# A change to a kernel

A Trainium2 kernel in Tile. Each change is traced through the code before it is run; then its result is given, and at the end why.

## The inputs

From the reference program:

~~~python
D_MODEL = 1024
BATCH = 1
SEQ = 256
DEPTH = 1
D_INNER = D_MODEL
M_WIDTH = D_INNER // 2
M_HEADS = 4
M_HEAD_DIM = M_WIDTH // M_HEADS
H_WIDTH = D_INNER - M_WIDTH
H_GROUPS = 8
HYENA_ORDER = 2
N_DIR = 2
CHUNK = 128
FILTER_EMB = 33
FILTER_HIDDEN = 64
N_SIN = 3
DECAY_TARGET = 1e-2
FAST_DECAY_PCT = 0.3
SLOW_DECAY_PCT = 1.5
D_FF = 4 * D_MODEL
N_GATE = 2 * N_DIR * M_HEADS
EPS = 1e-6
OFF_MQ = 0
OFF_MK = OFF_MQ + M_WIDTH
OFF_HV = OFF_MK + M_WIDTH
OFF_HX1 = OFF_HV + H_WIDTH
OFF_HX2 = OFF_HX1 + H_WIDTH
N_CONV = OFF_HX2 + H_WIDTH
OFF_MV = N_CONV
OFF_MO = OFF_MV + M_WIDTH
OFF_GATE = OFF_MO + M_WIDTH
N_IN = OFF_GATE + N_GATE
MIX_WIDTH = D_MODEL
ATTN_WIDTH = MIX_WIDTH // 2
POOL_WIDTH = MIX_WIDTH - ATTN_WIDTH
N_HEADS = 8
HEAD_DIM = ATTN_WIDTH // N_HEADS
DILATED_BRANCHES = ((128, 1), (512, 4), (2048, 16))
MAX_SPAN = 2048
Q_BLOCK = 128
POOL_WINDOWS = (2, 4, 8, 16)
POOL_GROUP = POOL_WIDTH // len(POOL_WINDOWS)
PEER_HEADS = 8
PEER_NKEYS = 128
N_MOD = 6
def setup_inputs(seed=0):
    out = dict(first_inputs(seed))
    for name, value in second_inputs(seed + 1).items():
        if name != "x":
            out[name + "_2"] = value
    return out
def setup_inputs(seed=0):
    import zlib
    import numpy as np
    out = dict(_drawn_inputs(seed))
    spreads = {}
    factors = {'b_ada_2': 7.25, 'norm1_g_2': 7.321, 'pool_scale_2': 5.168, 'norm2_g_2': 4.818}
    for name, (base, spread) in spreads.items():
        noise = np.random.default_rng([zlib.crc32(name.encode()), seed]).standard_normal(out[name].shape)
        drawn = base * np.exp(spread * noise) if base else spread * noise
        out[name] = __import__('jax').numpy.asarray(drawn.astype(out[name].dtype))
    for name, factor in factors.items():
        out[name] = (out[name] * factor).astype(out[name].dtype)
    return out
~~~

## The kernel

This version passes the check below. Parts that the changes do not touch are left out, as marked.

~~~python
import math
from contextlib import ExitStack
import numpy as np
import concourse.bass as bass
import concourse.tile as tile
from concourse import mybir
F32 = mybir.dt.float32
# ... lines 8 to 13 stand in the diff
S = 256
D = 1024
# ... lines 16 to 21 stand in the diff
        at = 0
        for name, n in (("mix_pre", 8), ("mlp_pre", 8), ("cw0", 20), ("cw1", 20), ("cw2", 20), ("cb", 20),
                        ("ynorm", 8), ("pool_scale", 4), ("c", 8), ("gate_b", 2), ("freq", 3), ("fb", 3),
                        ("norm1", 8)):
            _COLS[name] = (at, at + n)
            at += n
        _COLS["all"] = (0, at)
# ... lines 29 to 33 left out
NKEEP = 384
def kernel_body(tc, A, out):
    nc = tc.nc
    V, SC, G, PE = nc.vector, nc.scalar, nc.gpsimd, nc.tensor
    PS = bass.MemoryType.PSUM
    base, at = {}, 0
    for name, n in CHUNKS:
        base[name] = at
        at += n
    colmap = _cols_layout()
    cmap, at = {}, 0
    for name, n in CONST:
        cmap[name] = (at, at + n)
        at += n
# ... lines 48 to 59 stand in the diff
        nc.sync.dma_start(cols, A["cols"])
        cst = res.tile([128, NKEEP], F32, name="cst")
        nc.sync.dma_start(cst, A["cst"][:, :NKEEP])
        dft = []
        def col(name, i):
            a, _ = colmap[name]
            return cols[:, a + i:a + i + 1]
        def const(name):
            a, b = cmap[name]
            return cst[:, a:b] if b <= NKEEP else dft[0][:, a - NKEEP:b - NKEEP]
        ident = const("ident")
        ones = res.tile([128, 128], F32, name="ones")
# ... lines 72 to 95 left out
        def transposed(src, hi, lo, scale):
            for k in range(8):
                if k % 2 == 0:
                    p = bank()
                q = p[:, (k % 2) * 256:(k % 2) * 256 + 256]
                for t in range(2):
                    PE.transpose(q[:, t * 128:t * 128 + 128], src[t][:, k * 128:k * 128 + 128], ident)
                s, b = scale(k)
                if b is None:
                    if s is None:
                        SC.copy(hi[:, k, :], q)
                        V.tensor_sub(lo[:, k, :], q, hi[:, k, :].bitcast(F32))
                    else:
                        SC.activation(hi[:, k, :], q, AF.Copy, scale=s)
                        V.scalar_tensor_tensor(lo[:, k, :], q, s, hi[:, k, :].bitcast(F32), op0=OP.mult,
                                               op1=OP.subtract)
                else:
                    f = tiny.tile([128, 256], F32, name="tr_f")
                    V.tensor_scalar(f, q, s, b, op0=OP.mult, op1=OP.add)
                    SC.copy(hi[:, k, :], f)
                    V.tensor_sub(lo[:, k, :], f, hi[:, k, :].bitcast(F32))
        def bcast(name, parts=128, pool=res):
            a = A[name]
            n = a.shape[-1]
            t = pool.tile([parts, n], F32, name="bc_" + name)
# ... lines 121 to 148 stand in the diff
            dft.append(p1.tile([128, NCONST - NKEEP], F32, name="dft"))
            nc.sync.dma_start(dft[0], A["cst"][:, NKEEP:])
            wgate = raw.tile([128, 2048], F32, name="raw")
            nc.sync.dma_start(wgate, A["wg"])
            hn = [p1.tile([128, 8, 256], F32R, name="act_" + n) for n in ("hi", "lo")]
            xs = [p1.tile([128, D], F32, name=f"xs{t}") for t in range(2)]
# ... lines 155 to 159 left out
            with ExitStack() as fs:
                p0 = fs.enter_context(tc.tile_pool(name="p0", bufs=1))
# ... lines 162 to 169 left out
                for i in range(3):
# ... lines 171 to 174 left out
                    kk = p0.tile([64, 256], F32, name="kk")
# ... lines 176 to 186 left out
                for o in range(2):
# ... lines 188 to 203 left out
                    for k in range(2):
                        for nm_, m, src in (("c", "cosf", ev), ("s", "sinf", od)):
                            p = bank()
                            for t in range(2):
                                PE.matmul(p, const(m)[:, t * 256 + k * 128:t * 256 + k * 128 + 128], src[o][t],
                                          start=t == 0, stop=t == 1)
# ... lines 210 to 221 stand in the diff
            SC.activation(ab, ab, AF.Ln, bias=1.0)
            V.scalar_tensor_tensor(gf, gf, 0.0, ab, op0=OP.min, op1=OP.subtract)
            bc, cm = (p1.tile([128, 256], F32, name=n) for n in ("bcum", "cmax"))
            V.memset(bc, 0.0)
            V.memset(cm, 0.0)
            V.tensor_tensor_scan(bc[0:4], gf[0:4], gf[0:4], 0.0, op0=OP.add, op1=OP.bypass)
            V.tensor_tensor_scan(bc[32:36, ::-1], gf[32:36, ::-1], gf[32:36, ::-1], 0.0, op0=OP.add, op1=OP.bypass)
# ... lines 229 to 236 left out
            for st in range(2):
                PE.transpose(p[:, st * 128:st * 128 + 128], av[:, st * 128:st * 128 + 128], ident)
                PE.transpose(p[:, 256 + st * 128:384 + st * 128], nm[:, st * 128:st * 128 + 128], ident)
            aT = p1.tile([128, 2, 36], F32, name="aT")
            enm = p1.tile([128, 2, 36], F32, name="enm")
            pv = p.rearrange("p (a s r) -> p a s r", a=2, s=2)
            V.tensor_copy(aT, pv[:, 0, :, :36])
            SC.activation(enm, pv[:, 1, :, :36], AF.Exp)
# ... lines 245 to 255 stand in the diff
                                           op1=OP.add)
                    V.scalar_tensor_tensor(cv[i][:, :255], p[:, 1:], col("cw2", i), cv[i][:, :255], op0=OP.mult,
                                           op1=OP.add)
                    if i < 8:
                        SC.activation(cv[i], cv[i], AF.Silu)
                        continue
                    g, c = divmod(i - 8, 4)
                    q = bank()
                    for t in range(2):
                        if (g, t) not in tok:
                            tok[g, t] = pb.tile([128, 512], F32, name=f"tok{g}{t}")
                        PE.transpose(q[:, t * 128:t * 128 + 128], cv[i][:, t * 128:t * 128 + 128], ident)
                        SC.copy(tok[g, t][:, c * 128:c * 128 + 128], q[:, t * 128:t * 128 + 128])
# ... lines 269 to 281 stand in the diff
                conv_chunk(j)
            mv = [pb.tile([128, 512], F32, name=f"mv{t}") for t in range(2)]
            mo = [pb.tile([128, 512], F32, name=f"mo{t}") for t in range(2)]
            tok_major("mv", lambda t, p: SC.copy(mv[t], p))
            tok_major("mo", lambda t, p: SC.activation(mo[t], p, AF.Sigmoid))
            psw = {}
            for h in range(4):
                sp = bank()
# ... lines 290 to 292 left out
                for d in range(2):
                    r = h + 32 * d
                    e = bank()
                    sel = ident[:, r:r + 1].to_broadcast([128, 128])
# ... lines 297 to 311 left out
            for t in range(2):
# ... lines 313 to 326 left out
                for d in range(2):
# ... lines 328 to 334 left out
                    for h in range(4):
                        hs = slice(h * 128, h * 128 + 128)
# ... lines 337 to 343 left out
                for h in range(4):
                    hs = slice(h * 128, h * 128 + 128)
# ... lines 346 to 355 left out
            for o in range(2):
                zs = []
                for k in range(2):
# ... lines 359 to 364 left out
                    zc, zn, tmp = (s1.tile([128, 512], F32, name=n) for n in ("zc", "zn", "tmp"))
# ... lines 366 to 368 left out
                    tmp = s1.tile([128, 512], F32, name="tmp")
# ... lines 370 to 384 left out
            for t in range(2):
                sq = s1.tile([128, 512], F32, name="tmp")
                SC.activation(sq, z[t], AF.Square)
                ss = s1.tile([128, 8], F32, name="hss")
                V.tensor_reduce(ss, sq.rearrange("p (g c) -> p g c", g=8), axis=AX.X, op=OP.add)
                rs = s1.tile([128, 8], F32, name="hrs")
                rsqrt(rs, ss, 8, 1.0 / 64)
                V.tensor_mul(yy[t][:, 512:].rearrange("p (h c) -> p h c", h=8),
                             z[t].rearrange("p (h c) -> p h c", h=8), rs[:, :, None].to_broadcast([128, 8, 64]))
            yt = [p1.tile([128, 8, 256], F32R, name="act_" + n) for n in ("hi", "lo")]
            transposed(yy, yt[0], yt[1], lambda k: (col("ynorm", k), None))
# ... lines 396 to 409 stand in the diff
                    r = row_rstd(acc[t], scr[t])
                    for n in range(2):
                        s = slice(n * 512, n * 512 + 512)
                        V.scalar_tensor_tensor(scr[t][:, s], acc[t][n], r, gain[:, s], op0=OP.mult, op1=OP.mult)
# ... lines 414 to 420 stand in the diff
        SC.activation(silc, cols[:, colmap["c"][0]:colmap["c"][1]], AF.Silu)
        mod = pc_.tile([128, 6 * D], F32, name="mod")
        G.memset(mod, 0.0)
        nc.sync.dma_start(mod[0:1, :], A["b_ada"])
        def ada(i):
            k, third = divmod(i, 3)
            r = load("ada", i)
# ... lines 428 to 430 left out
        with ExitStack() as b2:
            p2 = b2.enter_context(tc.tile_pool(name="p2", bufs=1))
            s2 = b2.enter_context(tc.tile_pool(name="s2", bufs=2))
            xs = [p2.tile([128, D], F32, name=f"xs{t}") for t in range(2)]
            hn = [p2.tile([128, 8, 256], F32R, name="act_" + n) for n in ("hi", "lo")]
            for t in range(2):
                r = row_rstd(x[t], xs[t])
                V.tensor_scalar(xs[t], x[t], r, None, op0=OP.mult)
            transposed(xs, hn[0], hn[1], lambda k: (col("mlp_pre", k), None))
# ... lines 440 to 450 stand in the diff
                    hh = s2.tile([128, 256], F32R, name=f"hh{u}")
                    hl = s2.tile([128, 256], F32R, name=f"hl{u}")
# ... lines 453 to 465 stand in the diff
                    ai += 1
# ... lines 467 to 493 stand in the diff
            dbias = p3.tile([128, 8, 384], F32, name="dbias")
            nc.sync.dma_start(dbias, A["dbias"])
# ... lines 496 to 503 stand in the diff
                r = row_rstd(x[t], xs[t])
                V.tensor_scalar(xs[t], x[t], r, None, op0=OP.mult)
# ... lines 506 to 535 stand in the diff
                    for lev in range(g + 1):
                        sh = 1 << lev
                        nx = s3.tile([128, 256], F32, name="win")
                        SC.copy(nx[:, :sh], cur[:, :sh])
# ... lines 540 to 549 left out
            for t in range(2):
                n = 128 * (t + 1)
                ts = slice(t * 128, t * 128 + 128)
                for hp in range(4):
                    po = bank()
                    for u in range(2):
                        h = 2 * hp + u
                        us = slice(64 * u, 64 * u + 64)
                        sp = bank()
# ... lines 559 to 564 left out
                        SC.activation(sc[:, :n], sc[:, :n], AF.Exp, scale=0.125, bias=mx[:, 1:2],
                                      accum_out=mx[:, 2:3])
# ... lines 567 to 570 left out
                        pT = s3.tile([128, 256], F32, name="pT")
                        SC.copy(pT[:, :n], sp[:, 256:256 + n])
                        for st in range(t + 1):
                            PE.matmul(po[us, :128], va[st][:, h * 64:h * 64 + 64], pT[:, st * 128:st * 128 + 128],
                                      start=st == 0, stop=st == t)
                    SC.copy(mt[0][:, hp, ts], po[:, :128])
# ... lines 577 to 691 stand in the diff
def _constants():
    f = np.float32
    k = np.arange(256)
    ang = 2 * np.pi * (k[None, :] + 0.5) * k[:, None] / 512.0
    c, s = np.cos(ang), np.sin(ang)
    fwd = lambda m: m.reshape(2, 128, 256).transpose(1, 0, 2).reshape(128, 512)
    i = np.arange(128)
    le = i[:, None] <= i[None, :]
    parts = {
        "ident": np.eye(128), "cosf": fwd(c), "sinf": fwd(s), "cosi": fwd(c.T / 256.0), "sini": fwd(s.T / 256.0),
        "maskf": np.where(le, 0.0, NEG), "maskb": np.where(le.T, 0.0, NEG),
        "iota16": np.broadcast_to(np.tile(np.arange(16), 16), (128, 256)),
# ... lines 704 to 720 left out
    bias = np.where(ok, np.log(np.where(ok, cnt, 1.0)), 0.0)[None] - np.array(
        [2.0 ** (-(h + 1)) for h in range(8)])[:, None, None] * dl[None]
    bias = np.where(ok[None], bias * 8.0, NEG).astype(f)
    dbias = np.concatenate([bias[:, :128, :128], bias[:, 128:, :]], axis=2).transpose(1, 0, 2)
    return cst, window, zt, icnt, np.ascontiguousarray(dbias)
def kernel(**inputs):
    import concourse.bacc as _bacc
    from concourse.bass_utils import run_bass_kernel_spmd as _run
    I = {k: np.asarray(v) for k, v in inputs.items()}
# ... lines 730 to 770 left out
    w1p = np.zeros((64, 64), f)
    w1p[:33] = I["filt_w1"]
    hyf = np.concatenate([zt, w1p, I["filt_w2"], I["filt_w3"], I["filt_w4"]], axis=1)
    arrays = {
        "x": I["x"].reshape(2, 128, 1024), "cols": cols, "cst": cst, "ws": ws, "wg": wg, "hyf": hyf,
        "window": window, "filt_bias": I["filt_bias"].reshape(1, 1024), "b_ada": I["b_ada_2"],
# ... lines 777 to 783 stand in the diff
    args = {k: nc.dram_tensor("in_" + k, v.shape, mybir.dt.from_np(v.dtype), kind="ExternalInput").ap()
            for k, v in arrays.items()}
    out = nc.dram_tensor("out_0_dram", (1, 256, 1024), F32, kind="ExternalOutput").ap()
# ... lines 787 to 790 left out
~~~

## The check

Each version is built for the chip and then run in the instruction-level simulator with its race detector on. The run must end, and the outputs must be finite and agree with the reference within bounds. A version can fail by a data race, a semaphore race, a deadlock, NaN or inf, wrong values, a read of memory that it has not written, or a refusal by the build. The simulator fills memory that was never written with NaN and refuses most reads of bytes that still belong to an earlier tile. Tile gives a tile its slot at its first write; tiles of one tag take their slots in the order in which the code first writes them, while other ready work may be reordered; a deadlock over slots is found when the kernel is built.

## Change 1, to the kernel above

~~~diff
--- before.py
+++ after.py
@@ -8,6 +8,7 @@
 F32R = mybir.dt.float32r
 I32 = mybir.dt.int32
 U32 = mybir.dt.uint32
+BF = mybir.dt.bfloat16
 AF = mybir.ActivationFunctionType
 OP = mybir.AluOpType
 AX = mybir.AxisListType
@@ -16,6 +17,10 @@
 EPS = 1e-6
 MAGIC = 12582912.0
 NEG = -1e30
+ND = 192
+NG = 256 - ND
+NBLK = 128
+LEAD = 80
 _COLS = {}
 def _cols_layout():
     if not _COLS:
@@ -48,12 +53,15 @@
     NCONST = at
     with ExitStack() as top:
         res = top.enter_context(tc.tile_pool(name="res", bufs=1))
+        htp = top.enter_context(tc.tile_pool(name="htp", bufs=1))
         tiny = top.enter_context(tc.tile_pool(name="tiny", bufs=2))
+        xstack = ExitStack()
+        xp = xstack.enter_context(tc.tile_pool(name="xp", bufs=1))
         ptr = top.enter_context(tc.tile_pool(name="ptr", bufs=4, space=PS))
         pacc = top.enter_context(tc.tile_pool(name="pacc", bufs=1, space=PS))
         def bank():
             return ptr.tile([128, 512], F32, name="bank")
-        x = [res.tile([128, D], F32, name=f"x{t}") for t in range(2)]
+        x = [xp.tile([128, D], F32, name=f"x{t}") for t in range(2)]
         for t in range(2):
             nc.sync.dma_start(x[t], A["x"][t])
         cols = res.tile([128, colmap["all"][1]], F32, name="cols")
@@ -121,28 +129,39 @@
             nc.sync.dma_start(t, bass.AP(tensor=a.tensor, offset=a.offset, ap=[[0, parts], [1, n]]))
             return t
         streams = ExitStack()
-        raw = streams.enter_context(tc.tile_pool(name="raw", bufs=5, side="right"))
-        whl = streams.enter_context(tc.tile_pool(name="whl", bufs=2, side="right"))
+        raw = streams.enter_context(tc.tile_pool(name="raw", bufs=3, side="right"))
+        whl = streams.enter_context(tc.tile_pool(name="whl", bufs=3, side="right"))
         def load(name, i):
             r = raw.tile([128, 2048], F32, name="raw")
             nc.sync.dma_start(r, A["ws"][base[name] + i])
             return r
-        def split(r, n=2048):
-            h = whl.tile([128, 2048], F32R, name="whi")
-            l = whl.tile([128, 2048], F32R, name="wlo")
-            for j in range(0, n, 1024):
-                SC.copy(h[:, j:j + 1024], r[:, j:j + 1024])
-                V.tensor_sub(l[:, j:j + 1024], r[:, j:j + 1024], h[:, j:j + 1024].bitcast(F32))
+        def split(r, half, eng=V):
+            h = whl.tile([128, 1024], F32R, name="whi")
+            l = whl.tile([128, 1024], F32R, name="wlo")
+            src = r[:, half * 1024:half * 1024 + 1024]
+            SC.copy(h, src)
+            eng.tensor_sub(l, src, h.bitcast(F32))
             return h, l
+        def chunk(r):
+            hs = [split(r, 0), split(r, 1)]
+            def at(c, n):
+                h, l = hs[c // 1024]
+                c %= 1024
+                return h[:, c:c + n], l[:, c:c + n]
+            return at
         def mm3(o, lh, ll, rh, rl, start, stop):
             PE.matmul(o, ll, rh, start=start, stop=False)
             PE.matmul(o, lh, rl, start=False, stop=False)
             PE.matmul(o, lh, rh, start=False, stop=stop)
-        def chan_major(o, w, off, act):
-            h, l = w
-            for k in range(8):
-                s = slice(k * 256 + off, k * 256 + off + 128)
-                mm3(o, h[:, s], l[:, s], act[0][:, k, :], act[1][:, k, :], k == 0, k == 7)
+        def chan_pair(w, act, n=256):
+            ps, c = [bank(), bank()], 0
+            for hi, lo in act:
+                m = hi.shape[-1]
+                for k in range(8):
+                    for u in range(2):
+                        mm3(ps[u][:, c:c + m], *w(k * 256 + u * 128, 128), hi[:, k, :], lo[:, k, :], k == 0, k == 7)
+                c += m
+            return [p[:, :256] for p in ps]
         with ExitStack() as b1:
             p1 = b1.enter_context(tc.tile_pool(name="p1", bufs=1))
             s1 = b1.enter_context(tc.tile_pool(name="s1", bufs=2))
@@ -210,12 +229,10 @@
                             spec[o, k, nm_] = p1.tile([128, 512], F32, name=f"sp{o}{k}{nm_}")
                             SC.copy(spec[o, k, nm_], p)
             pb = b1.enter_context(tc.tile_pool(name="pb", bufs=1))
-            wgs = split(wgate)
+            wgs = chunk(wgate)
             gi, gf = (p1.tile([128, 256], F32, name="g" + n) for n in "if")
-            for j, dst in enumerate((gi, gf)):
-                p = bank()
-                chan_major(p[:, :256], wgs, j * 128, hn)
-                SC.activation(dst, p[:, :256], AF.Identity, bias=col("gate_b", j))
+            for j, (dst, p) in enumerate(zip((gi, gf), chan_pair(wgs, [hn]))):
+                SC.activation(dst, p, AF.Identity, bias=col("gate_b", j))
             ab = s1.tile([128, 256], F32, name="ab")
             V.scalar_tensor_tensor(ab, gf, -1.0, gf, op0=OP.mult, op1=OP.max)
             SC.activation(ab, ab, AF.Exp, scale=-1.0)
@@ -245,11 +262,9 @@
             cv = {}
             tok = {}
             def conv_chunk(j):
-                w = split(load("conv", j))
-                for u in range(2):
+                w = chunk(load("conv", j))
+                for u, p in enumerate(chan_pair(w, [hn])):
                     i = 2 * j + u
-                    p = bank()[:, :256]
-                    chan_major(p, w, u * 128, hn)
                     cv[i] = pb.tile([128, 256], F32, name=f"cv{i}") if i < 8 else s1.tile([128, 256], F32, name="cvh")
                     SC.activation(cv[i], p, AF.Identity, scale=col("cw1", i), bias=col("cb", i))
                     V.scalar_tensor_tensor(cv[i][:, 1:], p[:, :255], col("cw0", i), cv[i][:, 1:], op0=OP.mult,
@@ -269,13 +284,13 @@
             def tok_major(name, evac):
                 ps = [pacc.tile([128, 512], F32, name=f"acc{t}") for t in range(2)]
                 for c in range(2):
-                    h, l = split(load(name, c))
+                    w = chunk(load(name, c))
                     for kk in range(4):
                         k = 4 * c + kk
                         for t in range(2):
                             s = slice(t * 128, t * 128 + 128)
-                            w = slice(kk * 512, kk * 512 + 512)
-                            mm3(ps[t], hn[0][:, k, s], hn[1][:, k, s], h[:, w], l[:, w], k == 0, k == 7)
+                            ww = w(kk * 512, 512)
+                            mm3(ps[t], hn[0][:, k, s], hn[1][:, k, s], *ww, k == 0, k == 7)
                 for t in range(2):
                     evac(t, ps[t])
             for j in range(4):
@@ -396,14 +411,14 @@
             def out_proj(name, act):
                 acc = [[pacc.tile([128, 512], F32, name=f"acc{2 * t + n}") for n in range(2)] for t in range(2)]
                 for c in range(4):
-                    h, l = split(load(name, c))
+                    w = chunk(load(name, c))
                     for kk in range(2):
                         k = 2 * c + kk
                         for t in range(2):
                             s = slice(t * 128, t * 128 + 128)
                             for n in range(2):
-                                w = slice(kk * 1024 + n * 512, kk * 1024 + n * 512 + 512)
-                                mm3(acc[t][n], act[0][:, k, s], act[1][:, k, s], h[:, w], l[:, w], k == 0, k == 7)
+                                ww = w(kk * 1024 + n * 512, 512)
+                                mm3(acc[t][n], act[0][:, k, s], act[1][:, k, s], *ww, k == 0, k == 7)
                 return acc
             def add_normed(acc, gain, scr):
                 for t in range(2):
@@ -414,7 +429,8 @@
                     V.tensor_add(x[t], x[t], scr[t])
             xs = [p1.tile([128, D], F32, name=f"xs{t}") for t in range(2)]
             add_normed(out_proj("wout", yt), bcast("norm_mix_post", pool=p1), xs)
-        late = top.enter_context(tc.tile_pool(name="late", bufs=1))
+        rstack = ExitStack()
+        rowp = rstack.enter_context(tc.tile_pool(name="rowp", bufs=1))
         cond = ExitStack()
         pc_ = cond.enter_context(tc.tile_pool(name="pc", bufs=1))
         silc = pc_.tile([128, 8], F32, name="silc")
@@ -440,11 +456,9 @@
             acc = [[pacc.tile([128, 512], F32, name=f"acc{2 * t + n}") for n in range(2)] for t in range(2)]
             ai = 0
             for c in range(16):
-                w1 = split(load("w1", c))
+                w1 = chunk(load("w1", c))
                 hs = []
-                for u in range(2):
-                    p = bank()[:, :256]
-                    chan_major(p, w1, u * 128, hn)
+                for u, p in enumerate(chan_pair(w1, [hn])):
                     rl = s2.tile([128, 256], F32, name="relu")
                     SC.activation(rl, p, AF.Relu)
                     V.scalar_tensor_tensor(rl, p, 0.0, rl, op0=OP.max, op1=OP.mult)
@@ -453,13 +467,13 @@
                     SC.copy(hh, rl)
                     V.tensor_sub(hl, rl, hh.bitcast(F32))
                     hs.append((hh, hl))
-                h, l = split(load("w2", c))
+                w = chunk(load("w2", c))
                 for kk in range(2):
                     for t in range(2):
                         s = slice(t * 128, t * 128 + 128)
                         for n in range(2):
-                            w = slice(kk * 1024 + n * 512, kk * 1024 + n * 512 + 512)
-                            mm3(acc[t][n], hs[kk][0][:, s], hs[kk][1][:, s], h[:, w], l[:, w],
+                            ww = w(kk * 1024 + n * 512, 512)
+                            mm3(acc[t][n], hs[kk][0][:, s], hs[kk][1][:, s], *ww,
                                 c == 0 and kk == 0, c == 15 and kk == 1)
                 while ai < 24 and ai < (c + 1) * 1.6:
                     ada(ai)
@@ -467,27 +481,30 @@
             add_normed(acc, bcast("norm_mlp_post", pool=p2), xs)
         rows = {}
         def mod_row(i, name):
-            t = late.tile([128, D], F32, name="row_" + name)
+            t = rowp.tile([128, D], F32, name="row_" + name)
             for n in range(2):
                 p = bank()
                 PE.matmul(p, ones, mod[:, i * D + n * 512:i * D + n * 512 + 512], start=True, stop=True)
                 SC.copy(t[:, n * 512:n * 512 + 512], p)
             rows[name] = t
-        mcol = late.tile([128, 16], F32, name="mcol")
+        mcol = res.tile([128, 24], F32, name="mcol")
         p = bank()
-        for i in range(16):
-            PE.matmul(p[:, i:i + 1], mod[:, i * 128:i * 128 + 128], ones[:, 0:1], start=True, stop=True)
+        for i in range(24):
+            c = (i if i < 16 else 24 + i) * 128
+            PE.matmul(p[:, i:i + 1], mod[:, c:c + 128], ones[:, 0:1], start=True, stop=True)
+        V.tensor_copy(mcol[:, 16:24], p[:, 16:24])
         V.tensor_copy(mcol[:, 0:8], p[:, 0:8])
         V.scalar_tensor_tensor(mcol[:, 8:16], p[:, 8:16], 1.0, cols[:, colmap["norm1"][0]:colmap["norm1"][1]],
                                op0=OP.add, op1=OP.mult)
-        for i, name in ((2, "g1"), (3, "sh2"), (4, "sc2"), (5, "g2")):
+        for i, name in ((2, "g1"), (3, "sh2"), (4, "sc2")):
             mod_row(i, name)
         norm2 = bcast("norm2_g", pool=pc_)
         V.scalar_tensor_tensor(rows["sc2"], rows["sc2"], 1.0, norm2, op0=OP.add, op1=OP.mult)
         cond.close()
-        h2 = [late.tile([128, D], F32, name=f"h2_{t}") for t in range(2)]
-        eid = [late.tile([128, 128], I32, name=f"eid{t}") for t in range(2)]
-        gate = [late.tile([128, 128], F32, name=f"gate{t}") for t in range(2)]
+        hTd = [htp.tile([128, 8, ND], F32R, name="hTd_" + n) for n in ("hi", "lo")]
+        hTg = [htp.tile([128, 8, NG], F32R, name="hTg_" + n) for n in ("hi", "lo")]
+        h2dup = htp.tile([128, D], F32, name="h2dup")
+        xkeep = [tc.dram_tile([128, D], F32, name=f"xkeep{t}") for t in range(2)]
         with ExitStack() as b3:
             p3 = b3.enter_context(tc.tile_pool(name="p3", bufs=1))
             s3 = b3.enter_context(tc.tile_pool(name="s3", bufs=2))
@@ -496,8 +513,7 @@
             icnt = bcast("icnt", pool=p3)
             poolw = p3.tile([128, 4, 128], F32, name="poolw")
             nc.sync.dma_start(poolw, A["pool_w"])
-            skT = p3.tile([128, 2, 128], F32, name="skT")
-            nc.sync.dma_start(skT, A["subkeys"])
+            h2 = [p3.tile([128, D], F32, name=f"h2_{t}") for t in range(2)]
             xs = h2
             hn = [p3.tile([128, 8, 256], F32R, name="act_" + n) for n in ("hi", "lo")]
             for t in range(2):
@@ -506,30 +522,26 @@
             transposed(xs, hn[0], hn[1], lambda k: (mcol[:, 8 + k:9 + k], mcol[:, k:k + 1]))
             qk = [p3.tile([128, 256], F32, name=f"qk{i}") for i in range(8)]
             for j in range(4):
-                w = split(load("qkvu", j))
-                for u in range(2):
-                    p = bank()[:, :256]
-                    chan_major(p, w, u * 128, hn)
+                w = chunk(load("qkvu", j))
+                for u, p in enumerate(chan_pair(w, [hn])):
                     SC.copy(qk[2 * j + u], p)
             va = [p3.tile([128, 512], F32, name=f"va{t}") for t in range(2)]
             ps = [pacc.tile([128, 512], F32, name=f"acc{t}") for t in range(2)]
             for c in range(2):
-                h, l = split(load("qkvu", 4 + c))
+                w = chunk(load("qkvu", 4 + c))
                 for kk in range(4):
                     k = 4 * c + kk
                     for t in range(2):
                         s = slice(t * 128, t * 128 + 128)
-                        w = slice(kk * 512, kk * 512 + 512)
-                        mm3(ps[t], hn[0][:, k, s], hn[1][:, k, s], h[:, w], l[:, w], k == 0, k == 7)
+                        ww = w(kk * 512, 512)
+                        mm3(ps[t], hn[0][:, k, s], hn[1][:, k, s], *ww, k == 0, k == 7)
             for t in range(2):
                 SC.copy(va[t], ps[t])
             mt = [p3.tile([128, 8, 256], F32R, name="mt_" + n) for n in ("hi", "lo")]
             for j in range(2):
-                w = split(load("qkvu", 6 + j))
-                for u in range(2):
+                w = chunk(load("qkvu", 6 + j))
+                for u, p in enumerate(chan_pair(w, [hn])):
                     g = 2 * j + u
-                    p = bank()[:, :256]
-                    chan_major(p, w, u * 128, hn)
                     uu = s3.tile([128, 256], F32, name="uu")
                     SC.copy(uu, p)
                     cur = uu
@@ -577,115 +589,279 @@
                     V.tensor_sub(mt[1][:, hp, ts], po[:, :128], mt[0][:, hp, ts].bitcast(F32))
             acc = [[pacc.tile([128, 512], F32, name=f"acc{2 * t + n}") for n in range(2)] for t in range(2)]
             for c in range(4):
-                h, l = split(load("wout2", c))
+                w = chunk(load("wout2", c))
                 for kk in range(2):
                     k = 2 * c + kk
                     for t in range(2):
                         s = slice(t * 128, t * 128 + 128)
                         for n in range(2):
-                            w = slice(kk * 1024 + n * 512, kk * 1024 + n * 512 + 512)
-                            mm3(acc[t][n], mt[0][:, k, s], mt[1][:, k, s], h[:, w], l[:, w], k == 0, k == 7)
+                            ww = w(kk * 1024 + n * 512, 512)
+                            mm3(acc[t][n], mt[0][:, k, s], mt[1][:, k, s], *ww, k == 0, k == 7)
             for t in range(2):
                 for n in range(2):
                     s = slice(n * 512, n * 512 + 512)
                     V.tensor_mul(xs[t][:, s], acc[t][n], rows["g1"][:, s])
                 V.tensor_add(x[t], x[t], xs[t])
+                nc.scalar.dma_start(xkeep[t], x[t])
                 r = row_rstd(x[t], xs[t])
                 V.scalar_tensor_tensor(h2[t], x[t], r, rows["sc2"], op0=OP.mult, op1=OP.mult)
                 V.tensor_add(h2[t], h2[t], rows["sh2"])
-            ht = [p3.tile([128, 8, 256], F32R, name="act_" + n) for n in ("hi", "lo")]
-            transposed(h2, ht[0], ht[1], lambda k: (None, None))
-            scores = [p3.tile([128, 16, 128], F32, name=f"scores{t}") for t in range(2)]
+            for k in range(8):
+                p = bank()
+                for t in range(2):
+                    PE.transpose(p[:, t * 128:t * 128 + 128], h2[t][:, k * 128:k * 128 + 128], ident)
+                for (hi, lo), q in ((hTd, p[:, :ND]), (hTg, p[:, ND:256])):
+                    SC.copy(hi[:, k, :], q)
+                    V.tensor_sub(lo[:, k, :], q, hi[:, k, :].bitcast(F32))
+            for a in (0, 64):
+                V.tensor_copy(h2dup[a:a + 64], h2[1][64:128])
+        rstack.close()
+        xstack.close()
+        with ExitStack() as b4:
+            lp = b4.enter_context(tc.tile_pool(name="lp", bufs=1))
+            wk = b4.enter_context(tc.tile_pool(name="wk", bufs=2))
+            tl = lp.tile([128, LEAD, ND], F32, name="tl")
+            th = lp.tile([128, NBLK - LEAD, ND], F32, name="th")
+            IT, JT = (lp.tile([128, ND], BF, name=n) for n in ("IT", "JT"))
+            GP = lp.tile([128, 3, ND], BF, name="GP")
+            gidx = lp.tile([128, NG], I32, name="gidx")
+            gG, aG, wG = (lp.tile([128, NG], F32, name=n) for n in ("gG", "aG", "wG"))
+            ident2 = lp.tile([128, NG], F32, name="ident2")
+            V.tensor_add(ident2, ident[:, 0:64], ident[:, 64:128])
+            iotaj = lp.tile([128, 128, 4], BF, name="iotaj")
+            G.iota(iotaj, pattern=[[1, 128], [0, 4]], base=0, channel_multiplier=0,
+                   allow_small_or_imprecise_dtypes=True)
+            tks = ExitStack()
+            tk = tks.enter_context(tc.tile_pool(name="tk", bufs=1, side="right"))
+            iota16 = tk.tile([128, 16, 16], BF, name="iota16")
+            G.iota(iota16, pattern=[[1, 16], [0, 16]], base=0, channel_multiplier=0,
+                   allow_small_or_imprecise_dtypes=True)
+            skT = tk.tile([128, 2, 128], F32, name="skT")
+            nc.sync.dma_start(skT, A["subkeys"])
+            sc1 = tk.tile([128, 16, 128], F32, name="sc1")
+            sc0 = [pacc.tile([128, 512], F32, name=f"acc{i}") for i in range(4)]
             for j in range(8):
-                w = split(load("wq", j))
-                sp = bank()
-                for u in range(2):
-                    p = bank()[:, :256]
-                    chan_major(p, w, u * 128, ht)
-                    qt = s3.tile([128, 256], F32, name="qt")
+                ps = chan_pair(chunk(load("wq", j)), [hTd, hTg])
+                for u, p in enumerate(ps):
+                    qt = tk.tile([128, 256], F32, name=f"qt{u}")
                     SC.copy(qt, p)
-                    for t in range(2):
-                        PE.matmul(sp[:, t * 256 + u * 128:t * 256 + u * 128 + 128], qt[:, t * 128:t * 128 + 128],
-                                  skT[:, u, :], start=True, stop=True)
-                for t in range(2):
-                    V.tensor_copy(scores[t][:, 2 * j:2 * j + 2, :],
-                                  sp[:, t * 256:t * 256 + 256].rearrange("p (u n) -> p u n", u=2))
-            iota16 = const("iota16").rearrange("p (a b) -> p a b", a=16)
+                    c = 2 * j + u
+                    PE.matmul(sc0[c // 4][:, (c % 4) * 128:(c % 4) * 128 + 128], qt[:, :128], skT[:, u, :],
+                              start=True, stop=True)
+                    sp = bank()
+                    PE.matmul(sp[:, :128], qt[:, 128:], skT[:, u, :], start=True, stop=True)
+                    SC.copy(sc1[:, c, :], sp[:, :128])
+            spare = sc1.rearrange("p c n -> p (c n)").rearrange("p (a b) -> p a b", a=2)
+            def score(t, c):
+                return sc1[:, c, :] if t else sc0[c // 4][:, (c % 4) * 128:(c % 4) * 128 + 128]
             def top16(vals, idx, src, n):
-                tmp = s3.tile([128, 256], F32, name="tk_tmp")
+                tmp = tk.tile([128, 128], F32, name="tk_tmp")
                 V.max(vals[:, 0:8], src)
                 V.max_index(idx[:, 0:8], vals[:, 0:8], src)
                 V.match_replace(tmp[:, :n], vals[:, 0:8], src, -3e38)
                 V.max(vals[:, 8:16], tmp[:, :n])
                 V.max_index(idx[:, 8:16], vals[:, 8:16], tmp[:, :n])
-            def retrieve(t, h):
-                sv = s3.tile([128, 2, 16], F32, name="sv")
-                si = s3.tile([128, 2, 16], U32, name="si")
+            def retrieve(t):
+                sv = tk.tile([128, 8, 2, 16], F32, name="sv")
+                si = tk.tile([128, 8, 2, 16], U32, name="si")
+                for h in range(8):
+                    for u in range(2):
+                        top16(sv[:, h, u], si[:, h, u], score(t, 2 * h + u), 128)
+                        yield
+                sif = tk.tile([128, 8, 2, 16], BF, name="sif")
+                V.tensor_copy(sif, si)
+                cand = spare[:, 1, :896].rearrange("p (h c) -> p h c", h=8)
+                V.tensor_add(cand[:, :, :64].rearrange("p h (a b) -> p h a b", a=4),
+                             sv[:, :, 0, 0:4, None].to_broadcast([128, 8, 4, 16]),
+                             sv[:, :, 1, None, :].to_broadcast([128, 8, 4, 16]))
+                V.tensor_add(cand[:, :, 64:].rearrange("p h (a b) -> p h a b", a=12),
+                             sv[:, :, 0, 4:16, None].to_broadcast([128, 8, 12, 4]),
+                             sv[:, :, 1, None, 0:4].to_broadcast([128, 8, 12, 4]))
+                yield
+                tv = tk.tile([128, 8, 16], F32, name="tv")
+                tp = tk.tile([128, 8, 16], U32, name="tp")
+                for h in range(8):
+                    top16(tv[:, h], tp[:, h], cand[:, h], 112)
+                    yield
+                z = tk.tile([128, 8], F32, name="gz")
+                ge = tk.tile([128, 8, 16], F32, name="ge")
+                V.tensor_sub(ge, tv, tv[:, :, 0:1].to_broadcast([128, 8, 16]))
+                SC.activation(ge, ge, AF.Exp)
+                V.tensor_reduce(z, ge, axis=AX.X, op=OP.add)
+                V.reciprocal(z, z)
+                gate = tk.tile([128, 128], F32, name="gate")
+                V.tensor_mul(gate.rearrange("p (h s) -> p h s", h=8), ge, z[:, :, None].to_broadcast([128, 8, 16]))
+                yield
+                tpf = tp.rearrange("p h s -> p (h s)")
+                q = tk.tile([128, 4, 128], U32, name="q")
+                V.tensor_scalar(q[:, 0], tpf, 4, None, op0=OP.logical_shift_right)
+                V.tensor_scalar(q[:, 1], tpf, 2, None, op0=OP.logical_shift_right)
+                V.tensor_scalar(q[:, 2], tpf, 15, None, op0=OP.bitwise_and)
+                V.tensor_scalar(q[:, 3], tpf, 3, None, op0=OP.bitwise_and)
+                qf = tk.tile([128, 4, 128], F32, name="qf")
+                V.tensor_copy(qf, q)
+                m = tk.tile([128, 128], F32, name="m")
+                V.tensor_scalar(m, tpf, 64.0, None, op0=OP.is_ge)
+                ab = tk.tile([128, 2, 128], BF, name="ab")
+                d = tk.tile([128, 128], F32, name="d")
+                for u, off in ((0, -12.0), (1, 0.0)):
+                    V.scalar_tensor_tensor(d, qf[:, 2 * u + 1], off, qf[:, 2 * u], op0=OP.add, op1=OP.subtract)
+                    V.tensor_mul(d, d, m)
+                    V.tensor_add(ab[:, u], d, qf[:, 2 * u])
+                yield
+                sel = tk.tile([128, 2, 128], F32, name="sel")
                 for u in range(2):
-                    top16(sv[:, u], si[:, u], scores[t][:, 2 * h + u, :], 128)
-                sif = s3.tile([128, 2, 16], F32, name="sif")
-                V.tensor_copy(sif, si)
-                cand = s3.tile([128, 16, 16], F32, name="cand")
-                V.tensor_add(cand, sv[:, 0, :, None].to_broadcast([128, 16, 16]),
-                             sv[:, 1, None, :].to_broadcast([128, 16, 16]))
-                tv = s3.tile([128, 16], F32, name="tv")
-                tp = s3.tile([128, 16], U32, name="tp")
-                top16(tv, tp, cand.rearrange("p a b -> p (a b)"), 256)
-                ab = s3.tile([128, 2, 16], U32, name="ab")
-                V.tensor_scalar(ab[:, 0], tp, 4, None, op0=OP.logical_shift_right)
-                V.tensor_scalar(ab[:, 1], tp, 15, None, op0=OP.bitwise_and)
-                abf = s3.tile([128, 2, 16], F32, name="abf")
-                V.tensor_copy(abf, ab)
-                sel = s3.tile([128, 2, 16], F32, name="sel")
-                for u in range(2):
-                    oh = s3.tile([128, 16, 16], F32, name="oh")
-                    V.tensor_tensor(oh, abf[:, u, :, None].to_broadcast([128, 16, 16]), iota16, op=OP.is_equal)
-                    V.tensor_mul(oh, oh, sif[:, u, None, :].to_broadcast([128, 16, 16]))
-                    V.tensor_reduce(sel[:, u], oh, axis=AX.X, op=OP.add)
-                V.scalar_tensor_tensor(eid[t][:, h * 16:h * 16 + 16], sel[:, 0], 128.0, sel[:, 1], op0=OP.mult,
-                                       op1=OP.add)
-                z = s3.tile([128, 4], F32, name="gz")
-                V.tensor_scalar(z[:, 0:1], tv[:, 0:1], -1.0, None, op0=OP.mult)
-                e = s3.tile([128, 16], F32, name="ge")
-                SC.activation(e, tv, AF.Exp, bias=z[:, 0:1], accum_out=z[:, 1:2])
-                V.reciprocal(z[:, 2:3], z[:, 1:2])
-                V.tensor_scalar(gate[t][:, h * 16:h * 16 + 16], e, z[:, 2:3], None, op0=OP.mult)
+                    oh = spare[:, 0].bitcast(BF).rearrange("p (h a s) -> p h a s", h=8, a=16)
+                    V.tensor_tensor(oh, ab[:, u].rearrange("p (h s) -> p h s", h=8)[:, :, None, :].to_broadcast(
+                        [128, 8, 16, 16]), iota16[:, None, :, :].to_broadcast([128, 8, 16, 16]), op=OP.is_equal)
+                    V.tensor_mul(oh, oh, sif[:, :, u, :, None].to_broadcast([128, 8, 16, 16]))
+                    yield
+                    V.tensor_reduce(sel[:, u].rearrange("p (h s) -> p h s", h=8), oh.rearrange("p h a s -> p h s a"),
+                                    axis=AX.X, op=OP.add)
+                    yield
+                if t == 1:
+                    ef = tk.tile([128, 128], F32, name="d")
+                    V.scalar_tensor_tensor(ef, sel[:, 0], 128.0, sel[:, 1], op0=OP.mult, op1=OP.add)
+                    for a in (0, 64):
+                        V.tensor_copy(gidx[a:a + 64], ef[64:128, a:a + 64])
+                        V.tensor_copy(gG[a:a + 64], gate[64:128, a:a + 64])
+                p = bank()
+                for i, src in enumerate((sel[:, 0], sel[:, 1], gate)):
+                    PE.transpose(p[:, i * 128:i * 128 + 128], src, ident)
+                n = 128 if t == 0 else ND - 128
+                c = slice(t * 128, t * 128 + n)
+                V.tensor_copy(IT[:, c], p[:, 0:n])
+                V.tensor_copy(JT[:, c], p[:, 128:128 + n])
+                gt = tk.tile([128, 128], F32, name="m")[:, :n]
+                V.tensor_copy(gt, p[:, 256:256 + n])
+                for i in range(3):
+                    V.tensor_copy(GP[:, i, c], gt)
+                    if i < 2:
+                        V.tensor_sub(gt, gt, GP[:, i, c])
+                yield
+            blocks = {"ut": A["ut"], "v": A["v"].rearrange("(b p) d -> p b d", p=128)}
+            def stream(name, i, eng):
+                if i % 2 == 0:
+                    r = raw.tile([128, 2048], F32, name="raw")
+                    nc.sync.dma_start(r.rearrange("p (b c) -> p b c", b=2), blocks[name][:, i:i + 2, :])
+                    stream.r = r
+                return split(stream.r, i % 2, eng)
+            def expert_in(i, eng):
+                h, l = stream("ut", i, eng)
+                p = bank()[:, :ND]
+                for k in range(8):
+                    s = slice(k * 128, k * 128 + 128)
+                    mm3(p, h[:, s], l[:, s], hTd[0][:, k, :], hTd[1][:, k, :], k == 0, k == 7)
+                if i < LEAD:
+                    SC.activation(tl[:, i, :], p, AF.Gelu)
+                else:
+                    ga = wk.tile([128, ND], F32, name="ga")
+                    SC.activation(ga, p, AF.Gelu)
+                    V.tensor_mul(th[:, i - LEAD, :], th[:, i - LEAD, :], ga)
+            def scatter(t0):
+                oj, oi = (gp.tile([128, 128, 4], BF, name=n) for n in ("oj", "oi"))
+                c = slice(t0, t0 + 4)
+                V.tensor_tensor(oj, JT[:, None, c].to_broadcast([128, 128, 4]), iotaj, op=OP.is_equal)
+                V.tensor_tensor(oi, IT[:, None, c].to_broadcast([128, 128, 4]), iotaj, op=OP.is_equal)
+                og = []
+                for i in range(3):
+                    o = gp.tile([128, 128, 4], BF, name=f"og{i}")
+                    V.tensor_mul(o, oi, GP[:, i, None, c].to_broadcast([128, 128, 4]))
+                    og.append(o)
+                p = bank()
+                for t in range(4):
+                    for i in range(3):
+                        PE.matmul(p[:, t * 128:t * 128 + 128], oj[:, :, t], og[i][:, :, t], start=i == 0, stop=i == 2)
+                pv = p.rearrange("p (t i) -> p i t", t=4)
+                SC.copy(th[:, :, c], pv[:, LEAD:, :])
+                V.tensor_mul(tl[:, :, c], tl[:, :, c], pv[:, :LEAD, :])
+            def lo_eng(i):
+                return G if i % 2 else V
+            work = [g for t in (1, 0) for g in (retrieve(t),)]
+            def steps():
+                for g in work:
+                    yield from g
+            todo = steps()
+            for i in range(LEAD):
+                expert_in(i, lo_eng(i))
+                next(todo, None)
+            for _ in todo:
+                pass
+            tks.close()
+            gps = ExitStack()
+            gp = gps.enter_context(tc.tile_pool(name="gp", bufs=2, side="right"))
+            def gather(name, r):
+                u = gp.tile([128, D], F32, name="g_" + name)
+                G.indirect_dma_start(out=u, out_offset=None, in_=A[name],
+                                     in_offset=bass.IndirectOffsetOnAxis(ap=gidx[:, r:r + 1], axis=0))
+                return u
+            def gather_in(r):
+                u = gather("u", r)
+                scr = gp.tile([128, D], BF, name="scr", bufs=1)
+                V.tensor_tensor_reduce(scr, u, h2dup, op0=OP.mult, op1=OP.add, scale=1.0, scalar=0.0,
+                                       accum_out=aG[:, r:r + 1])
+                if r % 4 == 3:
+                    c = slice(r - 3, r + 1)
+                    SC.activation(wG[:, c], aG[:, c], AF.Gelu)
+                    V.tensor_mul(wG[:, c], wG[:, c], gG[:, c])
+            gi_ = 0
+            for i in range(LEAD, NBLK):
+                scatter((i - LEAD) * 4)
+                expert_in(i, G if i % 3 else V)
+                if i % 2:
+                    gather_in(gi_)
+                    gi_ += 1
+            y = [pacc.tile([128, 512], F32, name=f"acc{i}") for i in range(4)]
+            zb = wk.tile([128, 512], BF, name="zb", bufs=1)
+            V.memset(zb, 0.0)
+            for i in range(4):
+                PE.matmul(y[i], zb[:, :128], zb, start=True, stop=False, skip_group_check=True)
+            def gather_out(r):
+                v = gather("v", r)
+                dw = wk.tile([128, NG], F32, name="dw")
+                SC.activation(dw, ident2, AF.Copy, scale=wG[:, r:r + 1])
+                for dc in range(8):
+                    c = (dc % 2) * 256 + ND
+                    PE.matmul(y[dc // 2][:, c:c + NG], v[:, dc * 128:dc * 128 + 128], dw, start=False, stop=False,
+                              skip_group_check=True)
+            go_ = 0
+            for i in range(NBLK):
+                h, l = stream("v", i, lo_eng(i))
+                w = tl[:, i, :] if i < LEAD else th[:, i - LEAD, :]
+                whi = wk.tile([128, ND], F32R, name="wh")
+                wlo = wk.tile([128, ND], F32R, name="wl")
+                SC.copy(whi, w)
+                V.tensor_sub(wlo, w, whi.bitcast(F32))
+                for dc in range(8):
+                    c = (dc % 2) * 256
+                    s = slice(dc * 128, dc * 128 + 128)
+                    o = y[dc // 2][:, c:c + ND]
+                    for a, b in ((l, whi), (h, wlo), (h, whi)):
+                        PE.matmul(o, a[:, s], b, start=False, stop=False, skip_group_check=True)
+                if gi_ < NG:
+                    gather_in(gi_)
+                    gi_ += 1
+                while go_ < min(NG, i // 2 + 1):
+                    gather_out(go_)
+                    go_ += 1
+            gps.close()
+            streams.close()
+            fin_p = b4.enter_context(tc.tile_pool(name="fin", bufs=1, side="right"))
+            fin = bcast("final_g", pool=fin_p)
+            yS = fin_p.tile([128, 8, 256], F32, name="yS")
+            for dc in range(8):
+                SC.activation(yS[:, dc, :], y[dc // 2][:, (dc % 2) * 256:(dc % 2) * 256 + 256], AF.Copy,
+                              scale=mcol[:, 16 + dc:17 + dc])
             for t in range(2):
-                for h in range(8):
-                    retrieve(t, h)
-        streams.close()
-        with ExitStack() as b4:
-            uvp = b4.enter_context(tc.tile_pool(name="uvp", bufs=12))
-            s4 = b4.enter_context(tc.tile_pool(name="s4", bufs=4))
-            p4 = b4.enter_context(tc.tile_pool(name="p4", bufs=1))
-            fin = bcast("final_g", pool=p4)
-            for t in range(2):
-                y = [pacc.tile([128, 512], F32, name=f"acc{2 * t + n}") for n in range(2)]
-                act = p4.tile([128, 128], F32, name=f"act{t}")
-                scr = p4.tile([128, D], F32, name="scr")
-                for s0 in range(0, 128, 4):
-                    uv = []
-                    for s in range(s0, s0 + 4):
-                        u = uvp.tile([128, 2048], F32, name="uv")
-                        G.indirect_dma_start(out=u, out_offset=None, in_=A["uv"],
-                                             in_offset=bass.IndirectOffsetOnAxis(ap=eid[t][:, s:s + 1], axis=0))
-                        V.tensor_tensor_reduce(scr, u[:, :1024], h2[t], op0=OP.mult, op1=OP.add, scale=1.0,
-                                               scalar=0.0, accum_out=act[:, s:s + 1])
-                        uv.append(u)
-                    w = s4.tile([128, 4], F32, name="w")
-                    SC.activation(w, act[:, s0:s0 + 4], AF.Gelu)
-                    V.tensor_mul(w, w, gate[t][:, s0:s0 + 4])
-                    for i in range(4):
-                        dg = s4.tile([128, 128], F32, name="dg")
-                        SC.activation(dg, ident, AF.Copy, scale=w[:, i:i + 1])
-                        for n in range(2):
-                            PE.matmul(y[n], dg, uv[i][:, 1024 + n * 512:1536 + n * 512], start=s0 + i == 0,
-                                      stop=s0 + i == 127)
-                o = p4.tile([128, D], F32, name="o")
+                o = fin_p.tile([128, D], F32, name=f"o{t}")
+                nc.sync.dma_start(o, xkeep[t])
                 for n in range(2):
+                    p = bank()
+                    for c in range(4):
+                        PE.transpose(p[:, c * 128:c * 128 + 128], yS[:, 4 * n + c, t * 128:t * 128 + 128], ident)
                     s = slice(n * 512, n * 512 + 512)
-                    V.tensor_mul(o[:, s], y[n], rows["g2"][:, s])
-                V.tensor_add(o, o, x[t])
+                    V.tensor_add(o[:, s], o[:, s], p)
+                scr = fin_p.tile([128, D], F32, name="scr")
                 r = row_rstd(o, scr)
                 V.scalar_tensor_tensor(o, o, r, fin, op0=OP.mult, op1=OP.mult)
                 nc.sync.dma_start(out[0, t * 128:t * 128 + 128, :], o)
@@ -777,7 +953,8 @@
         "norm_mix_post": I["norm_mix_post"].reshape(1, -1), "norm_mlp_post": I["norm_mlp_post"].reshape(1, -1),
         "norm2_g": I["norm2_g_2"], "final_g": I["final_g_2"].reshape(1, -1), "dbias": dbias, "icnt": icnt,
         "pool_w": I["pool_w_2"][0].transpose(1, 0, 2), "subkeys": I["peer_subkeys_2"][0].transpose(2, 0, 1),
-        "uv": np.concatenate([I["peer_u_2"][0], I["peer_v_2"][0]], axis=1),
+        "u": I["peer_u_2"][0], "v": I["peer_v_2"][0],
+        "ut": I["peer_u_2"][0].reshape(128, 128, 8, 128).transpose(3, 0, 2, 1).reshape(128, 128, 1024),
     }
     arrays = {k: np.ascontiguousarray(v) for k, v in arrays.items()}
     nc = _bacc.Bacc("TRN2", target_bir_lowering=False, num_devices=1)
~~~

### Trace

1. The diff, hunk by hunk.
   - Constants: ND=192, NG=64, NBLK=128, LEAD=80, and a bf16 name.
   - Pools: `htp` and `xp` appear. `x` moves to `xp`, `raw` drops to 3 slots, and `whl` becomes 3 slots of 1024 columns.
   - `split`/`chunk`/`chan_pair` replace `split`/`chan_major`. Gate, conv, token-major, output projection, MLP and qkvu callers follow. `chan_pair` holds two `bank` slots.
   - `late` becomes `rowp`. `mcol` moves to `res` with 24 columns, and the g2 row goes.
   - `hTd`, `hTg`, `h2dup` and the DRAM tiles `xkeep` are new. `h2` moves to `p3`.
   - The tail of b3 writes the split transposes. `rstack` and `xstack` then close.
   - b4 is new: pools `lp`, `wk`, `tk`, then `gp`; scores, retrieval generators, expert streaming, scatter, gathers, the `y` accumulation and the output.
   - Inputs: `uv` becomes `u`, `v`, `ut`.

2. Do the `chunk` callers index correctly? For `c = k*256 + u*128`, k=0 gives column 0, k=4 gives column 1024, which is half 1 column 0, and k=7, u=1 gives 1920, which is half 1 column 896 to 1024. For `kk*512`, kk=1 stays in half 0 and kk=2 starts half 1. No slice crosses 1024. Two of three `whi` slots are held per chunk, and the next chunk's second half waits for a release by earlier matmuls. No cycle arises.

3. Can `chan_pair` exhaust PSUM? It takes two of four `bank` slots, conv adds `q`, and scores add `sp`, which makes three. `pacc` has four further banks, eight in all. With `[hTd, hTg]`, columns 0:192 complete before 192:256 start, so a start flag clearing the bank's bits (the Trainium skill's PSUM page) clears a finished group only.

4. Are the pools closed in stack order? b3 is closed, then `rowp`, then `xp`. `cond` closed before b3 opened. `xkeep[t]` is written from `x[t]` before `xstack.close()`. The order is consistent.

5. Space in the last phase, in bytes per partition.
   - `lp`: tl 61440, th 36864, IT/JT 768, GP 1152, gidx 256, three gG-like tiles 768, ident2 256, iotaj 1024; together 102528.
   - `wk`: ga, wh, wl 1536 each, dw 512, zb 1024; together 6144.
   - `htp`: 12288 + 4096 + 4096 = 20480. `raw` 24576, `whl` 24576.
   - `gp`: five bf16 tiles twice 10240, two gathers twice 16384, scr 2048; together 28672.
   - Sum 206976. Printed `res` adds 528 + 1536 + 512 + 96 = 2672, and `tr_f` 2048: 211696.

   Against about 208 KiB, about 1,100 bytes remain for the `res` and `tiny` tiles in unprinted lines. The total cannot be formed, so some doubt about a refusal remains.

6. The `tk` phase is smaller: sc1 8192, q and qf 4096, qt 2048, and the rest near 9 KB, about 23.6 KB against `gp`'s 28.7 KB.

7. Does `spare` destroy scores still needed? It aliases `sc1`. `work` runs t=1 first. Its sixteen `top16` calls read `sc1` before `cand` is written into `spare[:, 1]`. Then t=0 reads `sc0` in PSUM. Both `cand` and `oh` fit: 8·112 = 896 of 1024 fp32, and 8·16·16 = 2048 bf16 in 1024 fp32. Closed.

8. Do the generators finish? Each yields 16+1+8+1+1+4+1 = 32 times, 64 in total, below 80 trips. The drain loop follows anyway. `IT`, `JT`, `GP` get columns 128:192 from t=1 and 0:128 from t=0, so they are complete before any scatter.

9. Are the reduced candidates decoded rightly? The first 64 positions are 4×16, with a = pos>>4 and b = pos&15. From 64 on, a = (pos>>2) − 12, so pos 64 gives 4, and b = pos&3, which the mask `tpf >= 64` blends in. A pair of rank above 4 on both sides has at least 24 better or equal pairs, so the top 16 are covered.

10. Now the order of `scatter` and `expert_in` around `th`. The lead loop runs `expert_in(0..79)`, which only writes `tl[:, i, :]`. Then comes:
    `for i in range(LEAD, NBLK): scatter((i - LEAD) * 4); expert_in(i, ...)`.
    Scatter writes `SC.copy(th[:, :, c], pv[:, LEAD:, :])` with `c = slice(t0, t0 + 4)`: all 48 blocks, but four tokens only. `expert_in` for i ≥ 80 does `V.tensor_mul(th[:, i - LEAD, :], th[:, i - LEAD, :], ga)`: one block, all 192 tokens.

11. First trip, i=80: scatter(0) writes `th[:, 0:48, 0:4]`. Then `expert_in(80)` reads `th[:, 0, 0:192]`. Who wrote `th[:, 0, 4:192]`? The lines that touch `th` are the tile call, the scatter copy, this multiply and the later `w = th[...]`. No memset exists. So 188 of 192 columns per partition are read with no write in program order.

12. Could a reordering save it? Dependencies follow program order, so scatter(4) at i=81 writes a region that trip 80 read and wrote, and therefore comes after it. Middle trip i=104: scatter(96) has just filled columns 96:100, and `expert_in(104)` reads block 24 with columns 100:192 unwritten. Last trip, i=127: scatter(188) completes the columns, so only block 47 is read whole.

13. What follows in value? Later scatters also overwrite columns of block 0 with bare gates that never meet the Gelu factor. At i=81, columns 4:8 of block 0 become unmultiplied. Even with harmless bytes the result would be wrong for most of `th`. The unwritten bytes are met first.

14. What lies in those bytes? `th` is a fresh `lp` tile, at space released by the pools of b1 to b3, so it mostly holds earlier tiles' data. The multiply is thus a read of bytes that `th` never wrote, which the simulator refuses.

15. Remaining places, briefly. `scatter` multiplies `tl[:, :, c]` after all 80 blocks are written, so that side is whole. `gather_in` runs 24 times in this loop and 40 in the next, 64 in all. `gather_out(r)` at i needs r ≤ i//2, behind `gi_` = 25+i, so its group of four `wG` columns is ready. `y` is zeroed over each whole bank by `start=True` with `zb`, so later adds land on set bits. GpSimd's `tensor_sub` takes SBUF operands only. `xkeep` is read after its write through a tracked tile.

16. Weighing: the unwritten read of `th` at i=80 holds on every schedule and precedes the final output. The tight SBUF total could bring a refusal earlier, but it is not shown. The forecast is a failure by reading `th` columns that no scatter has written yet.

Verdict before the run: it reads memory that it has not written, or goes out of bounds (chance of passing: 3 in 100).

### Result

The version read memory that it had not written, or went out of bounds.

~~~text
RuntimeError: Attempt to read data for sbuf tensor th_5031 (id: 742) accessed memory that's potentially conflicting with
  - act_lo_3925 (line 518, 
~~~

## Trying a fix

Steps 10 to 12 found this fault: the message names `th_5031`, read where `act_lo_3925` lay before; the rest, after line 518, is cut. `expert_in(80)` follows only `scatter(0)`. All 48 scatters must precede the first `expert_in` that reads `th`; splitting the loop supplies that, where a memset would leave step 13's wrong products.

~~~diff
--- before.py
+++ after.py
@@ -808,4 +808,5 @@
             for i in range(LEAD, NBLK):
                 scatter((i - LEAD) * 4)
+            for i in range(LEAD, NBLK):
                 expert_in(i, G if i % 3 else V)
                 if i % 2:
~~~

The 48 scatters write columns 0 to 191 of all 48 blocks of `th`, so each later multiply reads one whole block and no scatter overwrites its product. `tl` is complete before the first scatter. The tiles and pools are the same, so the space total stays; gathers still number 24 before the last loop. The remaining risk is a fault in the gather or output phase that the failed run never reached. Chance of passing: 84 in 100.

The patched version passed the check.

The run confirms that all 48 scatters ahead of the first whole-block multiply suffice; it does not show that the multiply at i=80 was the refused read, and the patched version was not run on a chip. The patch cures the fault, overwriting of finished columns included. It gives up the interleaving of `scatter` with `expert_in` from block 80 on. Another way would keep the interleaving: `expert_in` multiplies only the columns already scattered and stores the bare Gelu values in the rest, and each `scatter` multiplies into the blocks already visited and copies into the others. Cutting the multiply alone would not do, because the columns scattered later would never meet the Gelu factor.

## Why change 1 failed

A read-modify-write like this multiply needs every entry it covers to be written earlier in program order, because Tile orders conflicting accesses as the code gives them and supplies no missing write. Before the change the expert phase filled no tile this way: `retrieve` finished `eid` and `gate` for both halves before the expert loop of b4 began.

The printed part of the message names `th` but not the reading line. The only reads of `th` in the code are the multiply in `expert_in` and the later `w = th[...]`, which comes after every column is written. The refused read is therefore one of the multiplies, and the one at i=80 is the first in program order.

A chip would be harmed too (not run): by the code, each product with stale bytes is later overwritten, but with bare gates that never meet the Gelu factor; `scatter(4)` does this to columns 4:8 of block 0.

The trace in hindsight. Steps 10 and 11 decided it, and the message confirms step 14. The recount corrects step 13, which says that the result would be wrong for most of `th`: block b keeps its first 4(b + 1) columns right, so 4512 of 9216 entries per partition are wrong, just under half; the forecast does not rest on it.

Step 5 rested partly on left-out lines: its printed sum of 211696 bytes leaves about 1,100. The result settles that doubt, because the failing version reached the simulator, and the patched version keeps the same tiles.

Step 13's second fault, gates that overwrite finished columns, is gone from the patched version: the last scatter stands before the first multiply into `th`.

To carry over. When two interleaved loops fill one tile along different axes, one by column group and one by block, take the first trip and check that each read-modify-write covers only entries that the other loop has already written, and that later plain writes spare finished entries.
